# A change to a kernel

A Trainium2 kernel in raw Bass. Each change is traced through the code before it is run; then its result is given, and at the end why.

## The inputs

From the reference program:

~~~python
D_MODEL = 1024
BATCH = 1
SEQ = 256
DEPTH = 2
N_A_LAYERS = DEPTH // 2
N_B_LAYERS = DEPTH - N_A_LAYERS
N_DENSE = (DEPTH + 1) // 2
N_MOE = DEPTH // 2
CONV_WIDTH = 3
ATT_GROUPS = ((128, 1), (512, 4), (2048, 16))
N_GROUPS = len(ATT_GROUPS)
HEAD_DIM = 64
HEADS_PER_GROUP = D_MODEL // 128
ATT_WIDTH = HEADS_PER_GROUP * HEAD_DIM
BLK = 128
D_FF = 11 * D_MODEL // 4
N_EXPERTS = 8
TOP_K = 2
D_EXPERT = 7 * D_MODEL // 2
ALPHA = (2.0 * DEPTH) ** 0.25
BETA = (8.0 * DEPTH) ** -0.25
LN_EPS = 1e-5
kernel_name = "hybrid_shortconv_dilatedattn_moe_deepnorm"
_drawn_inputs = setup_inputs
def setup_inputs(seed: int = 0) -> dict:
    key = jax.random.key(seed)
    ks = jax.random.split(key, 16)
    D = D_MODEL
    def nrm(k, shape, fan_in, scale=1.0):
        return jax.random.normal(k, shape, jnp.float32) * (scale * fan_in ** -0.5)
    return {
        'x': jax.random.normal(ks[0], (BATCH, SEQ, D), jnp.float32),
        'a_w_in': nrm(ks[1], (N_A_LAYERS, D, 3 * D), D),
        'a_conv': nrm(ks[2], (N_A_LAYERS, CONV_WIDTH, D), CONV_WIDTH),
        'a_w_out': nrm(ks[3], (N_A_LAYERS, D, D), D, BETA),
        'kv_w': nrm(ks[4], (D, N_GROUPS * 2 * ATT_WIDTH), D),
        'b_w_q': nrm(ks[5], (N_B_LAYERS, D, N_GROUPS * ATT_WIDTH), D),
        'b_w_o': nrm(ks[6], (N_B_LAYERS, ATT_WIDTH, D), ATT_WIDTH, BETA),
        'ffn_w_gate': nrm(ks[7], (N_DENSE, D, D_FF), D),
        'ffn_w_up': nrm(ks[8], (N_DENSE, D, D_FF), D),
        'ffn_w_down': nrm(ks[9], (N_DENSE, D_FF, D), D_FF, BETA),
        'moe_w_router': nrm(ks[10], (N_MOE, D, N_EXPERTS), D),
        'moe_w_gate': nrm(ks[11], (N_MOE, N_EXPERTS, D, D_EXPERT), D),
        'moe_w_up': nrm(ks[12], (N_MOE, N_EXPERTS, D, D_EXPERT), D),
        'moe_w_down': nrm(ks[13], (N_MOE, N_EXPERTS, D_EXPERT, D), D_EXPERT, BETA),
        'ln_g': 1.0 + 0.02 * jax.random.normal(ks[14], (DEPTH, 2, D), jnp.float32),
        'ln_b': 0.02 * jax.random.normal(ks[15], (DEPTH, 2, D), jnp.float32),
    }
def setup_inputs(seed=0):
    import zlib
    import numpy as np
    out = dict(_drawn_inputs(seed))
    spreads = {}
    factors = {}
    for name, (base, spread) in spreads.items():
        noise = np.random.default_rng([zlib.crc32(name.encode()), seed]).standard_normal(out[name].shape)
        drawn = base * np.exp(spread * noise) if base else spread * noise
        out[name] = __import__('jax').numpy.asarray(drawn.astype(out[name].dtype))
    for name, factor in factors.items():
        out[name] = (out[name] * factor).astype(out[name].dtype)
    return out
~~~

## The kernel

This version passes the check below. Parts that the changes do not touch are left out, as marked.

~~~python
from contextlib import ExitStack
import concourse.bass as bass
from concourse import mybir
F32 = mybir.dt.float32
F32R = mybir.dt.float32r
I32 = mybir.dt.int32
BF16 = mybir.dt.bfloat16
ALU = mybir.AluOpType
ACT = mybir.ActivationFunctionType
AX_X = mybir.AxisListType.X
P = 128
BANK = 512
# ... lines 13 to 16 left out
class Chain:
    def __init__(self, eng, sem):
        self.eng, self.sem, self.n = eng, sem, 0
    def link(self, ins):
        ins.then_inc(self.sem, 1)
        self.n += 1
        self.eng.wait_ge(self.sem, self.n)
def hybrid_trunk(nc, x, a_w_in, a_conv, a_w_out, kv_w, b_w_q, b_w_o, ffn_w_gate, ffn_w_up, ffn_w_down,
                 moe_w_router, moe_w_gate, moe_w_up, moe_w_down, ln_g, ln_b, tables, out):
    _, SEQ, D = x.shape
# ... lines 27 to 30 left out
    E = moe_w_gate.shape[1]
# ... lines 32 to 36 left out
    NG = b_w_q.shape[2] // AW
    TT = SEQ // P
    KD = D // P
    HALF = D // BANK
    CH = 512
    CT = CH // P
    QI = 256
    assert TT == 2 and KD == 8 and HALF == 2 and CW == 3 and H == 8 and NG == 3 and E == 8
    assert KD * QI == ITEM and 2 * D == ITEM
    NCA = D // CH
    NFULL = F // CH
    assert F - NFULL * CH == QI
    NC = FE // CH
    assert NC * CH == FE and NC % 2 == 1
# ... lines 51 to 56 stand in the diff
        def sem(name):
            return ctx.enter_context(nc.semaphore(name))
        raw = sb("raw", [P, RAW, ITEM])
        wh = sb("wh", [P, SPLIT, ITEM], F32R)
        wl = sb("wl", [P, SPLIT, ITEM], F32R)
        tok = sb("tok", [P, TT, D])
        chh = sb("chh", [P, KD, SEQ], F32R)
        chl = sb("chl", [P, KD, SEQ], F32R)
        parts = sb("parts", [P, 2, ITEM], F32R)
        res = sb("res", [P, TT, D])
        gb = sb("gb", [P, 2, D])
        tab = sb("tab", [P, 9, P])
        NPAR = (8 + CW) * KD
        pcol = sb("pcol", [P, NPAR])
        zero = sb("zero", [P, BANK], BF16)
        ones = sb("ones", [P, P])
        wr = sb("wr", [P, KD, E])
        flag = sb("flag", [P, 1], I32)
        stats = sb("stats", [P, TT, HALF, 6])
        mv = sb("mv", [P, TT, 4])
        soft = sb("soft", [P, 2, 4])
        lg = sb("lg", [P, TT, E])
        pr = sb("pr", [P, TT, E])
        prio = sb("prio", [P, E])
        hot = sb("hot", [P, 2, TT, E])
# ... lines 82 to 90 stand in the diff
        def view(size, fresh=False):
            if fresh:
                cut[0] = 0
            a = arena[:, cut[0]:cut[0] + size]
            cut[0] += size
            assert cut[0] <= 12288
            return a
        prow = arena[:, 12288 - P:]
        UPAD = SEQ + CW - 1
        gateB = view(CT * SEQ, True).rearrange("p (c t) -> p c t", c=CT)
        gateC = view(CT * SEQ).rearrange("p (c t) -> p c t", c=CT)
        upad = view(CT * UPAD).rearrange("p (c t) -> p c t", c=CT)
        conv = view(CT * SEQ).rearrange("p (c t) -> p c t", c=CT)
        mixh = parts[:, 0, :].rearrange("p (c t) -> p c t", c=KD)
# ... lines 105 to 119 left out
        pick = view(SEQ).rearrange("p (t s) -> p t s", t=TT)
# ... lines 121 to 123 left out
        ye = view(D)
        wsel = view(SEQ).rearrange("p (t s) -> p t s", t=TT)
        xeh = parts[:, 0, 0:KD * P].rearrange("p (k s) -> p k s", k=KD)
        xel = parts[:, 1, 0:KD * P].rearrange("p (k s) -> p k s", k=KD)
        hTh = parts[:, 0, KD * P:KD * P + 2 * CH].rearrange("p (b n) -> p b n", b=2)
        hTl = parts[:, 1, KD * P:KD * P + 2 * CH].rearrange("p (b n) -> p b n", b=2)
        masks = tab[:, 0:6, :].rearrange("p (g k) s -> p g k s", k=2)
        ident = tab[:, 6, :]
        tri = tab[:, 7, :]
        slots = tab[:, 8, :]
        ps = ctx.enter_context(nc.psum_tensor("ps", [P, 8, BANK], F32))
        def banks(a, n):
            return ps[:, a:a + n, :].rearrange("p b n -> p (b n)")
        landed = [sem(f"landed{i}") for i in range(RAW)]
# ... lines 138 to 144 stand in the diff
        conv_ok = sem("conv_ok")
        rank_ok = sem("rank_ok")
        xT_ps = sem("xT_ps")
        chan_a, chan_d = sem("chan_act"), sem("chan_dve")
        ch_high, ch_low = sem("ch_high"), sem("ch_low")
        gate_sb = sem("gate_sb")
        u_read = sem("u_read")
        mixT_ok = sem("mixT_ok")
        res_ok = sem("res_ok")
        var_ok, dev_ok = sem("var_ok"), sem("dev_ok")
        mix_part = sem("mix_part")
        norm_ok = sem("norm_ok")
        tok_ok = sem("tok_ok")
        silu_ok, hid_ok = sem("silu_ok"), sem("hid_ok")
# ... lines 159 to 165 left out
        log_ps, rank_ps = sem("log_ps"), sem("rank_ps")
# ... lines 167 to 169 left out
        pick_ok = sem("pick_ok")
# ... lines 171 to 173 left out
        xe_ps, xe_high, xe_ok = sem("xe_ps"), sem("xe_high"), sem("xe_ok")
# ... lines 175 to 182 left out
        x_d = x[0].rearrange("(t p) d -> p t d", p=P)
# ... lines 184 to 193 left out
        class Phase:
# ... lines 195 to 198 left out
            def done(self, k, rnd=0):
                return rnd * self.per + (self.start + k)
            def landed(self, k, rnd=0):
                return rnd * (16 * (self.per // RAW)) + 16 * ((self.start + k) // RAW + 1)
# ... lines 203 to 210 left out
        dense_z = Phase(7)
        qkv_w = Phase(6, NG)
        att_o = Phase(2)
        ORDER = [("gate", 0), ("up", 0)]
        for c in range(1, NC):
            ORDER += [("gate", c), ("up", c), ("down", c - 1)]
        ORDER += [("down", NC - 1)]
        expert_w = Phase(PER_EXPERT, 2 * E)
        AT = {what: 2 * n for n, what in enumerate(ORDER)}
        @block.sync
        def _(sp):
            def load(phase, k, view_, src, rnd=0):
                if not isinstance(rnd, int) or phase.done(k, rnd) >= RAW:
# ... lines 224 to 231 stand in the diff
            for i in range(NCA):
                for part in range(3):
                    for q in range(2):
                        load(conv_w, 2 * part + q, as_cols, cols(a_w_in[0], part * D + i * CH + q * QI), i)
            for q in range(4):
                load(conv_o, q, as_rows, rows(a_w_out[0], q * 2 * P))
            for q in range(2):
                load(dense_0, q, as_cols, cols(ffn_w_gate[0], q * QI))
            with sp.Fori(0, NFULL - 1) as i:
                for q in range(2):
                    load(dense_w, q, as_cols, cols(ffn_w_up[0], i * CH + q * QI), i)
                for q in range(2):
                    load(dense_w, 2 + q, as_cols, cols(ffn_w_gate[0], i * CH + (CH + q * QI)), i)
# ... lines 245 to 254 left out
            with sp.Fori(0, NG) as g:
# ... lines 256 to 263 left out
            def expert(j, e):
                wg, wu, wd = (w[0][bass.ds(e, 1)].rearrange("o a b -> (o a) b") for w in (moe_w_gate, moe_w_up, moe_w_down))
                for n, (part, c) in enumerate(ORDER):
                    for q in range(2):
                        if part == "down":
                            load(expert_w, 2 * n + q, as_rows, rows(wd, c * CH + q * 2 * P), j)
                        else:
                            load(expert_w, 2 * n + q, as_cols, cols(wg if part == "gate" else wu, c * CH + q * QI), j)
            with sp.Fori(0, E) as j:
                expert(j, j)
            sp.wait_ge(flag_ok, 1)
            over = sp.value_load(flag[0:1, 0:1], min_val=0, max_val=1)
            with sp.If(over > 0):
                with sp.Fori(E, 2 * E) as j:
                    expert(j, j - E)
            with sp.Else():
                sp.nop()
            for t in range(TT):
                for h in range(HALF):
                    d = slice(h * BANK, (h + 1) * BANK)
                    sp.wait_ge(fin_ok, HALF * t + h + 1)
                    sp.dma_start(out_d[:, t, d], res[:, t, d]).then_inc(stored, 16)
            sp.wait_ge(stored, 16 * TT * HALF)
        @block.gpsimd
        def _(pool):
# ... lines 289 to 294 stand in the diff
                    pool.wait_ge(tok_ok, 2 * n)
                for v, vec in enumerate((ln_g, ln_b)):
                    pool.dma_start(gb[:, v, :], vec[n // 2, n % 2:n % 2 + 1, :].to_broadcast([P, D])).then_inc(gb_in, 16)
                if n == 3:
                    break
                pool.wait_ge(gb_in, 32 * (n + 1))
                pool.wait_ge(xT_ps, HALF * TT * (n + 2))
                for v, op in enumerate((ALU.mult, ALU.add)):
                    if v:
                        pool.wait_ge(tok_ok, 2 * n + 1)
                    pool.tensor_tensor(tok[:], tok[:], gb[:, v:v + 1, :].to_broadcast([P, TT, D]), op).then_inc(tok_ok, 1)
        @block.tensor
        def _(pe):
            def piece(phase, k, rnd=0):
# ... lines 309 to 314 stand in the diff
                pe.matmul(out, sh, mh, start=start, stop=False)
                pe.matmul(out, sh, ml, start=False, stop=False)
                return pe.matmul(out, sl, mh, start=False, stop=stop)
            def turn_stream(t, h):
                for k in range(h * KD // HALF, (h + 1) * KD // HALF):
                    last = pe.transpose(banks(2 + 2 * t, 2)[:, k * P:(k + 1) * P], tok[:, t, k * P:(k + 1) * P], ident)
                last.then_inc(xT_ps, 1)
            def chan_cols(bank, phase, places, rnd=0):
                for q, n in enumerate(places):
                    hi, lo = (as_cols(w) for w in piece(phase, n, rnd))
                    for i in range(QI // P):
                        o = banks(bank, 2)[:, (2 * q + i) * SEQ:(2 * q + i + 1) * SEQ]
                        c = slice(i * P, (i + 1) * P)
# ... lines 328 to 331 left out
            def rows_part(w, stationary, i, t, h, start, stop):
                c, d = slice(t * P, (t + 1) * P), slice(h * BANK, (h + 1) * BANK)
                return product(ps[:, 4 + 2 * t + h, :], [a[:, c] for a in stationary], [a[:, i, d] for a in w], start, stop)
            def tok_rows(phase, places, stationary, start, rnd=0, first=0):
                for q, n in enumerate(places):
                    w = [as_rows(a) for a in piece(phase, n, rnd)]
# ... lines 338 to 347 left out
                        for q, m in enumerate(places):
                            if len(ws) <= q:
                                ws.append([as_rows(a) for a in piece(phase, m)])
                            if (t, h, q) == (TT - 1, HALF - 1, 1):
                                turn_normalised(n, 0)
                            for i in range(2):
                                last = rows_part(ws[q], [a[:, first + 2 * q + i, :] for a in stationary], i, t, h,
                                                 start and q == 0 and i == 0, q == 1 and i == 1)
                            if (t, h) == (TT - 1, HALF - 1):
                                last.then_inc(pieces, 1)
                        if (t, h) != (TT - 1, HALF - 1):
                            last.then_inc(mix_part, 1)
            def turn_normalised(n, t):
# ... lines 361 to 371 stand in the diff
            pe.wait_ge(ch_low, 2 * TT)
            with pe.Fori(0, NCA) as i:
                for part, bank in enumerate((0, 6, 2)):
                    if part == 1:
                        pe.wait_ge(mixT_ok, i + 1)
                    chan_cols(bank, conv_w, (2 * part, 2 * part + 1), i)
                pe.wait_ge(gate_sb, i * 2 + 1)
            pe.wait_ge(gate_sb, NCA * 2)
            for i in range(NCA):
                pe.wait_ge(mixT_ok, i + 2)
                if i < NCA - 1:
                    tok_rows(conv_o, (2 * i, 2 * i + 1), (mixh, mixl), i == 0, first=i * CT)
# ... lines 384 to 390 stand in the diff
            for b in range(4):
                pe.matmul(ps[:, 4 + b, :], zero[:, 0:P], zero[:], start=True, stop=False)
            chan_cols(0, dense_0, (0, 1))
            hidT = (hidh, hidl)
            with pe.Fori(0, NFULL - 1) as i:
                chan_cols(2, dense_w, (0, 1), i)
                pe.wait_ge(silu_ok, i + 1)
                chan_cols(0, dense_w, (2, 3), i)
                pe.wait_ge(hid_ok, i + 1)
                tok_rows(dense_w, (4, 5), hidT, False, i)
            chan_cols(2, dense_z, (0, 1))
            pe.wait_ge(silu_ok, NFULL)
            chan_cols(0, dense_z, (2,))
# ... lines 404 to 409 left out
            with pe.Fori(0, NG) as g:
# ... lines 411 to 413 left out
                for q in range(2):
                    hi, lo = (as_cols(w) for w in piece(qkv_w, 4 + q, g))
                    for t in range(TT):
                        c = slice(t * P, (t + 1) * P)
                        for k in range(KD):
                            last = product(ps[:, 4 + t, q * QI:(q + 1) * QI], (chh[:, k, c], chl[:, k, c]),
# ... lines 420 to 446 left out
            def outputs(n):
# ... lines 448 to 453 left out
                for g in range(NG):
                    for k in range(w):
                        j = g * w + k
                        c = g * AW + (2 * pair + h) * HD
                        last = pe.matmul(ps[HD * h:HD * h + HD, 6 + m % 2, 0:P], val[:, k, c:c + HD],
                                         probT[:, n % 2, j * P:(j + 1) * P], start=(j == 0), stop=(j == NG * w - 1))
                last.then_inc(o_ps, 1)
            N = len(units)
            for n in range(N + 3):
                if n < N:
                    scores(n)
                if 2 <= n < N + 2:
                    turn_probs(n - 2)
                if n >= 3:
                    outputs(n - 3)
# ... lines 469 to 474 stand in the diff
                pe.wait_ge(chan_d, TT * 3 + t + 1)
                pe.wait_ge(chan_a, TT * 3 + t + 1)
                for k in range(KD):
# ... lines 478 to 489 stand in the diff
                    for t in range(TT):
# ... lines 491 to 497 stand in the diff
                        for k in range(KD):
                            last = product(ps[:, 2 * (c % 2) + part, q * QI:(q + 1) * QI], (xeh[:, k, :], xel[:, k, :]),
                                           (hi[:, k, :], lo[:, k, :]), k == 0, k == KD - 1)
                        last.then_inc(pieces, 1)
                def turn_hid(c):
                    pe.wait_ge(ehid, j * NC + c + 1)
                    for i in range(CT):
                        last = pe.transpose(ps[:, 6, i * P:(i + 1) * P], hid[:, i * P:(i + 1) * P], ident)
                    last.then_inc(ht_ps, 1)
                def down(c):
                    pe.wait_ge(ht_ok, j * NC + c + 1)
                    for q in range(2):
                        hi, lo = (as_rows(w) for w in piece(expert_w, AT["down", c] + q, j))
                        for i in range(2):
                            n = 2 * q + i
                            b = slice(n * P, (n + 1) * P)
                            for h in range(HALF):
                                d = slice(h * BANK, (h + 1) * BANK)
# ... lines 516 to 522 stand in the diff
                    gate_up(c, 0)
                    if c:
                        turn_hid(c - 1)
                    gate_up(c, 1)
                    if c:
                        down(c - 1)
                    if c == 2:
                        pe.wait_ge(wsel_ok, j + 1)
                        for t in range(TT):
# ... lines 532 to 543 stand in the diff
                                         start=True, stop=True)
                    last.then_inc(comb_ps, 1)
# ... lines 546 to 561 stand in the diff
        def _(act):
            G, B = 0, 4 * KD
            def round_piece(phase, k, rnd=0):
                act.wait_ge(landed[phase.raw(k)], phase.landed(k, rnd))
                if not isinstance(rnd, int) or phase.done(k, rnd) >= SPLIT:
                    act.wait_ge(pieces, phase.done(k + 1 - SPLIT, rnd))
                act.copy(wh[:, phase.split(k), :], raw[:, phase.raw(k), :]).then_inc(high_ok, 1)
            def chan_tile(n, t):
                c = slice(t * P, (t + 1) * P)
                src = ps[:, 3 + 2 * t, :].rearrange("p (k t) -> p k t", t=P)
                act.wait_ge(xT_ps, HALF * (TT * n + t) + 2)
                if n == 0:
                    act.copy(chan[:, 4:8, c], src).then_inc(chan_a, 1)
                else:
# ... lines 576 to 587 left out
            def scale_rows(n, t):
# ... lines 589 to 591 left out
                for h in range(HALF):
                    d = slice(h * BANK, (h + 1) * BANK)
                    act.activation(tok[:, t, d], res[:, t, d], ACT.Identity, scale=mv[:, t, 2:3],
# ... lines 595 to 610 left out
            with act.Fori(0, NCA) as i:
# ... lines 612 to 634 left out
            with act.Fori(0, NFULL - 1) as i:
# ... lines 636 to 646 left out
            with act.Fori(0, NG) as g:
# ... lines 648 to 664 left out
                act.wait_ge(pT_ps, n + 1)
                if n >= 2:
                    act.wait_ge(o_ps, n - 1)
                act.copy(probT[:, n % 2, 0:w], banks(4, 2)[:, 0:w]).then_inc(pT_ok, 1)
            round_piece(expert_w, 0)
            for n in range(TT * H + 2):
                if n < TT * H:
                    exp_unit(n)
                if n >= 2:
                    copy_probs(n - 2)
            normalise(2, expert_w, 1)
            act.wait_ge(lgap_ok, 1)
            act.activation(gate2[:, 1, :], gate2[:, 0, :], ACT.Exp).then_inc(lexp_ok, 1)
# ... lines 678 to 684 stand in the diff
                        silu(j, 0)
                    if part == "down" and c < NC - 1 and n % 2 == 0:
                        silu(j, c + 1)
                        round_hid(j, c)
                    if n == AT["down", 2]:
                        act.wait_ge(wT_ps, j + 1)
# ... lines 691 to 698 stand in the diff
                act.copy(ye[:, 0:BANK], ps[:, 4, :]).then_inc(ye_ok, 1)
            def silu(j, c):
                act.wait_ge(pieces, expert_w.done(AT["gate", c] + 2, j))
                act.activation(sg[:, c % 2, :], ps[:, 2 * (c % 2), :], ACT.Silu).then_inc(esilu, 1)
            def round_hid(j, c):
                act.wait_ge(ht_ps, j * NC + c + 1)
# ... lines 705 to 721 stand in the diff
                act.wait_ge(var_ok, TT * 3 + t + 1)
                act.activation(mv[:, t, 2:3], mv[:, t, 1:2], ACT.Sqrt).then_inc(dev_ok, 1)
        @block.vector
        def _(dve):
            chain = Chain(dve, dve_steps)
            G, B, C = 0, 4 * KD, 8 * KD
            def rest_piece(phase, k, rnd=0):
                dve.wait_ge(high_ok, phase.done(k + 1, rnd))
                s = phase.split(k)
                dve.tensor_tensor(wl[:, s, :], raw[:, phase.raw(k), :], wh[:, s, :].bitcast(F32),
                                  ALU.subtract).then_inc(low_ok, 1)
            def chan_tile(n, t):
                c = slice(t * P, (t + 1) * P)
                src = ps[:, 2 + 2 * t, :].rearrange("p (k t) -> p k t", t=P)
# ... lines 736 to 738 left out
                else:
                    for k in range(4):
                        m = (n - 1) * KD + k
                        last = dve.tensor_scalar(chan[:, k, c], src[:, k, :], pcol[:, G + m:G + m + 1],
                                                 pcol[:, B + m:B + m + 1], ALU.mult, ALU.add)
# ... lines 744 to 752 left out
            def variance(t, last):
                chain.link(last)
                chain.link(dve.bn_aggr(mv[:, t, 0:2], stats[:, t, :, :]))
                dve.tensor_scalar(mv[:, t, 1:2], mv[:, t, 1:2], EPS, None, ALU.add).then_inc(var_ok, 1)
            def scales(n, t):
                dve.wait_ge(dev_ok, TT * n + t + 1)
                chain.link(dve.reciprocal(mv[:, t, 2:3], mv[:, t, 2:3]))
                dve.tensor_scalar(mv[:, t, 3:4], mv[:, t, 0:1], mv[:, t, 2:3], -1.0, ALU.mult, ALU.mult).then_inc(res_ok, 1)
            def residual(n, done, phase, k):
                if n:
                    dve.wait_ge(tok_ok, 2 * n)
                for t in range(TT):
                    for h in range(HALF):
# ... lines 766 to 770 left out
                        chain.link(dve.scalar_tensor_tensor(out=res[:, t, d], in0=tok[:, t, d], scalar=ALPHA,
                                                            in1=ps[:, 4 + 2 * t + h, :], op0=ALU.mult, op1=ALU.add))
# ... lines 773 to 777 left out
                rest_piece(phase, k)
# ... lines 779 to 782 left out
            dve.tensor_copy(pcol[:], ps[:, 0, 0:NPAR]).then_inc(par_done, 1)
            dve.memset(soft[:], 0.0).then_inc(v_ok, 1)
            for k in range(2):
                rest_piece(conv_w, k)
            def taps(w, i, c):
                return pcol[:, bass.ds(i * CT + (C + w * KD + c), 1)]
            with dve.Fori(0, NCA) as i:
                for k in range(2, 8):
                    rest_piece(conv_w, k, i)
                dve.wait_ge(pieces, conv_w.done(6, i))
                dve.wait_ge(gate_sb, i * 2 + 2)
                dve.tensor_tensor(upad[:, :, CW - 1:], banks(2, 2).rearrange("p (c t) -> p c t", c=CT), gateC,
                                  ALU.mult).then_inc(u_read, 1)
                dve.wait_ge(u_read, i + 1)
                for c in range(CT):
                    last = dve.tensor_scalar(conv[:, c, :], upad[:, c, 0:SEQ], taps(0, i, c), None, ALU.mult)
                last.then_inc(conv_ok, 1)
                for w in range(1, CW):
                    dve.wait_ge(conv_ok, i * CW + w)
                    for c in range(CT):
                        last = dve.scalar_tensor_tensor(out=conv[:, c, :], in0=upad[:, c, w:w + SEQ], scalar=taps(w, i, c),
                                                        in1=conv[:, c, :], op0=ALU.mult, op1=ALU.add)
                    last.then_inc(conv_ok, 1)
                dve.wait_ge(conv_ok, i * CW + CW)
                dve.tensor_tensor(conv, conv, gateB, ALU.mult).then_inc(msplit, 1)
# ... lines 808 to 812 left out
            rest_piece(conv_o, 2)
            rest_piece(conv_o, 3)
            rest_piece(dense_0, 0)
            residual(0, conv_o.done(4), dense_0, 1)
            def hidden(i, w, done, at=0):
# ... lines 818 to 820 left out
                dve.tensor_tensor(sgd[:, 0:w], banks(2, 2)[:, 0:w], sgd[:, 0:w], ALU.mult).then_inc(hsplit, 1)
# ... lines 822 to 825 left out
            rest_piece(dense_w, 0)
            rest_piece(dense_w, 1)
            with dve.Fori(0, NFULL - 1) as i:
                rest_piece(dense_w, 2, i)
                rest_piece(dense_w, 3, i)
                hidden(i, CT * SEQ, dense_w.done(2, i))
                for k in range(4, 8):
                    rest_piece(dense_w, k, i)
            rest_piece(dense_z, 2)
            rest_piece(dense_z, 3)
            hidden(NFULL - 1, CT * SEQ, dense_z.done(2))
            rest_piece(dense_z, 4)
            rest_piece(dense_z, 5)
            hidden(NFULL, QI // P * SEQ, dense_z.done(4), at=CT * SEQ)
            rest_piece(dense_z, 6)
            rest_piece(dense_z, 7)
            residual(1, dense_z.done(7), dense_z, 8)
            with dve.Fori(0, NG) as g:
                for k in range(2, 8):
                    rest_piece(qkv_w, k, g)
                dve.wait_ge(pieces, qkv_w.done(6, g))
                dve.tensor_copy(val[:, :, bass.ds(g * AW, AW)], ps[:, 4:4 + TT, :]).then_inc(v_ok, 1)
            def maximum(n):
# ... lines 849 to 856 left out
                chain.link(dve.tensor_tensor_reduce(out=dst, in0=src, in1=m, scale=1.0, scalar=-3.0e38,
                                                    op0=ALU.add, op1=ALU.max, accum_out=soft[:, n % 2, 0:1]))
                dve.tensor_scalar(soft[:, n % 2, 1:2], soft[:, n % 2, 0:1], -SCALE, None, ALU.mult).then_inc(max_ok, 1)
            def divide(n):
                w = NG * ((n // 2 % 2) + 1) * P
                dve.wait_ge(exp_ok, n + 1)
                chain.link(dve.reciprocal(soft[:, n % 2, 3:4], soft[:, n % 2, 2:3]))
                dve.tensor_scalar(masked[n % 4][:, 0:w], masked[n % 4][:, 0:w], soft[:, n % 2, 3:4], None,
                                  ALU.mult).then_inc(prob_ok, 1)
            def keep_outputs(m):
                dve.wait_ge(o_ps, 2 * m + 2)
                t = m % TT
                c = slice(t * P, (t + 1) * P)
                src = ps[:, 6 + m % 2, 0:P]
                chain.link(dve.tensor_copy(atth[:, m // TT, c], src))
# ... lines 872 to 877 stand in the diff
                if 1 <= n <= N:
                    divide(n - 1)
                if n >= 4 and (n - 4) % 2 == 1:
                    keep_outputs((n - 4) // 2)
            residual(2, att_o.done(2), expert_w, 1)
            dve.wait_ge(log_ps, 1)
            dve.tensor_copy(lg[:], ps[:, 0, 0:TT * E].rearrange("p (t e) -> p t e", t=TT))
            chain.link(dve.tensor_scalar(prio[:], slots[:, 0:E], -1.0, float(P), ALU.mult, ALU.add))
            for choice in range(2):
                chain.link(dve.tensor_reduce(top[:, choice, :], lg[:], AX_X, ALU.max))
                for t in range(TT):
                    last = dve.scalar_tensor_tensor(out=pr[:, t, :], in0=lg[:, t, :], scalar=top[:, choice, t:t + 1],
                                                    in1=prio[:], op0=ALU.is_equal, op1=ALU.mult)
                chain.link(last)
                chain.link(dve.tensor_reduce(pm[:], pr[:], AX_X, ALU.max))
                for t in range(TT):
                    last = dve.tensor_scalar(hot[:, choice, t, :], pr[:, t, :], pm[:, t:t + 1], None, ALU.is_equal)
                chain.link(last)
                if choice == 0:
# ... lines 897 to 918 stand in the diff
                                             ALU.is_equal, ALU.mult)
                last.then_inc(done, 1)
            picker(pick, 0, sel, pick_ok)
            chain.link(dve.tensor_reduce(peak[:], ps[:, 1, 2 * E:3 * E], AX_X, ALU.max))
            chain.link(dve.tensor_scalar(flag[:], peak[:], float(P), None, ALU.is_gt))
            dve.wait_ge(tok_ok, 2 * 3)
            dve.tensor_scalar(res[:], tok[:], ALPHA, None, ALU.mult).then_inc(comb_ok, 1)
            dve.engine_nop().then_inc(flag_ok, 1)
            def rest_xe(n):
# ... lines 928 to 934 stand in the diff
                                      ALU.subtract).then_inc(ht_ok, 1)
                def hidden(c):
                    dve.wait_ge(esilu, j * NC + c + 1)
                    dve.wait_ge(pieces, expert_w.done(AT["up", c] + 2, j))
                    dve.tensor_tensor(hid, ps[:, 2 * (c % 2) + 1, :], sg[:, c % 2, :], ALU.mult).then_inc(ehid, 1)
                for n in range(2, PER_EXPERT):
# ... lines 941 to 947 stand in the diff
                        if n == AT["up", h] + 4:
# ... lines 949 to 979 stand in the diff
                for h in range(HALF):
                    last = half_rows(t, h)
                variance(t, last)
                dve.wait_ge(gb_in, 32 * 4)
                chain.link(dve.scalar_tensor_tensor(out=res[:, t, :], in0=res[:, t, :], scalar=mv[:, t, 0:1],
                                                    in1=gb[:, 0, :], op0=ALU.subtract, op1=ALU.mult))
                dve.wait_ge(dev_ok, TT * 3 + t + 1)
                chain.link(dve.reciprocal(mv[:, t, 2:3], mv[:, t, 2:3]))
                for h in range(HALF):
                    d = slice(h * BANK, (h + 1) * BANK)
                    dve.scalar_tensor_tensor(out=res[:, t, d], in0=res[:, t, d], scalar=mv[:, t, 2:3], in1=gb[:, 1, d],
                                             op0=ALU.mult, op1=ALU.add).then_inc(fin_ok, 1)
def launch_tables(P, window_spans):
# ... lines 993 to 1007 left out
def kernel(**inputs):
# ... lines 1009 to 1018 left out
    tables = launch_tables(128, ((128, 1), (128, 4), (128, 16)))
    arrays["tables_dram"] = tables
    args.append(nc.dram_tensor("tables_dram", tables.shape, _mybir.dt.float32, kind="ExternalInput").ap())
# ... lines 1022 to 1025 left out
~~~

## The check

Each version is built for the chip and then run in the instruction-level simulator with its race detector on. The run must end, and the outputs must be finite and agree with the reference within bounds. A version can fail by a data race, a semaphore race, a deadlock, NaN or inf, wrong values, a read of memory that it has not written, or a refusal by the build. The simulator fills memory that was never written with NaN and refuses most reads of bytes that still belong to an earlier tile.

## Change 1, to the kernel above

~~~diff
--- before.py
+++ after.py
@@ -51,6 +51,7 @@
     PER_EXPERT = 6 * NC
     assert PER_EXPERT % RAW == 0 and RAW % SPLIT == 0
     SCALE = HD ** -0.5
+    WARM = (10, 10, 14, 14, 16)
     with ExitStack() as ctx:
         def sb(name, shape, dt=F32):
             return ctx.enter_context(nc.sbuf_tensor(name, shape, dt))
@@ -82,9 +83,9 @@
         top = sb("top", [P, 2, TT])
         pm = sb("pm", [P, TT])
         gate2 = sb("gate2", [P, 4, TT])
-        sel = sb("sel", [P, E + 1, TT])
-        comb = sb("comb", [P, E + 1, TT])
-        rank = sb("rank", [P, E + 1, TT])
+        sel = sb("sel", [P, E, TT])
+        comb = sb("comb", [P, E, TT])
+        rank = sb("rank", [P, E, TT])
         peak = sb("peak", [P, 1])
         arena = sb("arena", [P, 12288])
         cut = [0]
@@ -138,7 +139,8 @@
         high_ok = sem("high_ok")
         low_ok = sem("low_ok")
         pieces = sem("pieces")
-        x_in, tab_in, par_in, gb_in, wr_in = (sem(n) for n in ("x_in", "tab_in", "par_in", "gb_in", "wr_in"))
+        tab_in, par_in, mask_in, gb_in, wr_in = (sem(n) for n in ("tab_in", "par_in", "mask_in", "gb_in", "wr_in"))
+        x_in = [sem(f"x_in{t}") for t in range(TT)]
         const_set = sem("const_set")
         dve_steps = sem("dve_steps")
         par_t, par_done = sem("par_t"), sem("par_done")
@@ -224,8 +226,9 @@
                     sp.wait_ge(low_ok, phase.done(k + 1 - RAW, rnd))
                 s = phase.raw(k)
                 sp.dma_start(view_(raw[:, s, :]), src).then_inc(landed[s], 16)
-            sp.dma_start(tab[:], tables.rearrange("n p s -> p n s")).then_inc(tab_in, 16)
-            sp.dma_start(tok[:], x_d).then_inc(x_in, 16)
+            sp.dma_start(tab[:, 6:9, :], tables[6:9].rearrange("n p s -> p n s")).then_inc(tab_in, 16)
+            for t in range(TT):
+                sp.dma_start(tok[:, t, :], x_d[:, t, :]).then_inc(x_in[t], 16)
             sp.dma_start(prow[0:4 * KD, :], ln_g.rearrange("l n (k p) -> (l n k) p", p=P)).then_inc(par_in, 16)
             sp.dma_start(prow[4 * KD:8 * KD, :], ln_b.rearrange("l n (k p) -> (l n k) p", p=P)).then_inc(par_in, 16)
             sp.dma_start(prow[8 * KD:(8 + CW) * KD, :], a_conv[0].rearrange("w (k p) -> (w k) p", p=P)).then_inc(par_in, 16)
@@ -289,6 +292,7 @@
             pool.memset(zero[:], 0.0).then_inc(const_set, 1)
             pool.memset(ones[:], 1.0).then_inc(const_set, 1)
             pool.wait_ge(pieces, conv_w.done(2))
+            pool.dma_start(tab[:, 0:6, :], tables[0:6].rearrange("n p s -> p n s")).then_inc(mask_in, 16)
             pool.dma_start(wr[:], moe_w_router[0].rearrange("(k p) e -> p k e", p=P)).then_inc(wr_in, 16)
             for n in range(4):
                 if n:
@@ -309,6 +313,9 @@
                 pe.wait_ge(low_ok, phase.done(k + 1, rnd))
                 s = phase.split(k)
                 return wh[:, s, :], wl[:, s, :]
+            def keep_warm(n):
+                for _ in range(n):
+                    pe.matmul(ps[:, 1, :], zero[:, 0:P], zero[:], start=True, stop=True)
             def product(out, stationary, moving, start, stop):
                 sh, sl = stationary
                 mh, ml = moving
@@ -361,11 +368,14 @@
                 for h in range(HALF):
                     pe.wait_ge(norm_ok, HALF * (TT * n + t) + h + 1)
                     turn_stream(t, h)
+            pe.wait_ge(const_set, 1)
+            keep_warm(WARM[0])
             pe.wait_ge(tab_in, 16)
-            pe.wait_ge(x_in, 16)
             for t in range(TT):
+                pe.wait_ge(x_in[t], 16)
                 for h in range(HALF):
                     turn_stream(t, h)
+            keep_warm(WARM[1])
             pe.wait_ge(par_in, 48)
             pe.transpose(ps[:, 0, 0:NPAR], prow[0:NPAR, :], ident[0:NPAR, 0:NPAR]).then_inc(par_t, 1)
             pe.wait_ge(par_done, 1)
@@ -384,7 +394,9 @@
                 else:
                     last_rows(0, conv_o, (2 * i, 2 * i + 1), (mixh, mixl), i == 0, first=i * CT)
             def after_norm(n):
+                keep_warm(WARM[2])
                 turn_normalised(n, 1)
+                keep_warm(WARM[3])
                 pe.wait_ge(ch_low, 2 * TT * (n + 2))
             after_norm(0)
             pe.wait_ge(const_set, 2)
@@ -469,6 +481,7 @@
             pe.wait_ge(o_ok, H // 2 * TT)
             pe.wait_ge(max_ok, N)
             last_rows(2, att_o, (0, 1), (atth, attl), True)
+            keep_warm(WARM[2])
             turn_normalised(2, 1)
             pe.wait_ge(wr_in, 16)
             for t in range(TT):
@@ -478,12 +491,13 @@
                     last = pe.matmul(ps[:, 0, t * E:(t + 1) * E], chan[:, k, t * P:(t + 1) * P], wr[:, k, :],
                                      start=(k == 0), stop=(k == KD - 1))
             last.then_inc(log_ps, 1)
+            keep_warm(WARM[4])
             pe.wait_ge(sel_ok, 1)
-            pe.matmul(ps[:, 1, 0:E], tri, sel[:, 0:E, 0], start=True, stop=True)
-            pe.matmul(ps[:, 1, E:2 * E], tri, sel[:, 0:E, 1], start=True, stop=False)
-            pe.matmul(ps[:, 1, E:2 * E], ones[:], sel[:, 0:E, 0], start=False, stop=True)
-            pe.matmul(ps[:, 1, 2 * E:3 * E], ones[:], sel[:, 0:E, 0], start=True, stop=False)
-            pe.matmul(ps[:, 1, 2 * E:3 * E], ones[:], sel[:, 0:E, 1], start=False, stop=True).then_inc(rank_ps, 1)
+            pe.matmul(ps[:, 1, 0:E], tri, sel[:, :, 0], start=True, stop=True)
+            pe.matmul(ps[:, 1, E:2 * E], tri, sel[:, :, 1], start=True, stop=False)
+            pe.matmul(ps[:, 1, E:2 * E], ones[:], sel[:, :, 0], start=False, stop=True)
+            pe.matmul(ps[:, 1, 2 * E:3 * E], ones[:], sel[:, :, 0], start=True, stop=False)
+            pe.matmul(ps[:, 1, 2 * E:3 * E], ones[:], sel[:, :, 1], start=False, stop=True).then_inc(rank_ps, 1)
             pe.wait_ge(tok_ok, 2 * 3)
             def gather():
                 for k in range(KD):
@@ -491,7 +505,7 @@
                         last = pe.matmul(banks(2, 2)[:, k * P:(k + 1) * P], tok[:, t, k * P:(k + 1) * P],
                                          pick[:, t, :], start=(t == 0), stop=(t == TT - 1))
                 last.then_inc(xe_ps, 1)
-            def expert(j, rnd):
+            def expert(j, final=False):
                 def gate_up(c, part):
                     for q in range(2):
                         hi, lo = (as_cols(w) for w in piece(expert_w, AT[("gate", "up")[part], c] + q, j))
@@ -516,7 +530,7 @@
                                 last = product(ps[:, 4 + h, :], (hTh[:, c % 2, b], hTl[:, c % 2, b]),
                                                (hi[:, i, d], lo[:, i, d]), c == 0 and n == 0, c == NC - 1 and n == CT - 1)
                         last.then_inc(pieces, 1)
-                pe.wait_ge(xe_ok, j + 1 + rnd)
+                pe.wait_ge(xe_ok, j + 1)
                 for c in range(NC):
                     if c == 1:
                         pe.wait_ge(comb_ok, j * 2 + 1)
@@ -532,12 +546,14 @@
                             last = pe.transpose(ps[:, 7, t * P:(t + 1) * P], wsel[:, t, :], ident)
                         last.then_inc(wT_ps, 1)
                 turn_hid(NC - 1)
-                pe.wait_ge(pick_ok, j + 2 + rnd)
-                gather()
+                if not final:
+                    pe.wait_ge(pick_ok, j + 2)
+                    gather()
                 down(NC - 1)
                 pe.wait_ge(ye_ok, j * 2 + 2)
                 pe.wait_ge(wT_ok, j + 1)
-                pe.wait_ge(xe_ok, j + 2 + rnd)
+                if not final:
+                    pe.wait_ge(xe_ok, j + 2)
                 for t in range(TT):
                     for h in range(HALF):
                         last = pe.matmul(ps[:, 2 * t + h, :], back[:, t * P:(t + 1) * P], ye[:, h * BANK:(h + 1) * BANK],
@@ -546,16 +562,18 @@
                 pe.wait_ge(comb_ok, j * 2 + 2)
             pe.wait_ge(pick_ok, 1)
             gather()
-            with pe.Fori(0, E) as j:
-                expert(j, 0)
+            with pe.Fori(0, E - 1) as j:
+                expert(j)
+            expert(E - 1, final=True)
             pe.wait_ge(flag_ok, 1)
             over = pe.value_load(flag[0:1, 0:1], min_val=0, max_val=1)
             with pe.If(over > 0):
-                pe.wait_ge(pick_ok, E + 2)
+                pe.wait_ge(pick_ok, E + 1)
                 pe.wait_ge(comb_ok, 2 * E + 1)
                 gather()
-                with pe.Fori(E, 2 * E) as j:
-                    expert(j, 1)
+                with pe.Fori(E, 2 * E - 1) as j:
+                    expert(j)
+                expert(2 * E - 1, final=True)
             with pe.Else():
                 pe.nop()
         @block.scalar
@@ -678,7 +696,7 @@
             def round_xe(n):
                 act.wait_ge(xe_ps, n)
                 act.copy(xeh, banks(2, 2).rearrange("p (k s) -> p k s", k=KD)).then_inc(xe_high, 1)
-            def expert(j, rnd, last=False):
+            def expert(j, final=False):
                 for n in range(2, PER_EXPERT):
                     part, c = ORDER[n // 2]
                     if n == AT["gate", 1]:
@@ -691,8 +709,8 @@
                         act.copy(back, ps[:, 7, 0:SEQ]).then_inc(wT_ok, 1)
                     round_piece(expert_w, n, j)
                 round_hid(j, NC - 1)
-                round_xe(j + 2 + rnd)
-                if not last:
+                if not final:
+                    round_xe(j + 2)
                     for n in range(2):
                         round_piece(expert_w, PER_EXPERT + n, j)
                 act.wait_ge(pieces, expert_w.done(PER_EXPERT, j))
@@ -705,17 +723,17 @@
                 act.copy(hTh[:, c % 2, :], ps[:, 6, :]).then_inc(ht_high, 1)
             round_xe(1)
             with act.Fori(0, E - 1) as j:
-                expert(j, 0)
-            expert(E - 1, 0, last=True)
+                expert(j)
+            expert(E - 1, final=True)
             act.wait_ge(flag_ok, 1)
             over = act.value_load(flag[0:1, 0:1], min_val=0, max_val=1)
             with act.If(over > 0):
                 for n in range(2):
                     round_piece(expert_w, n, E)
-                round_xe(E + 2)
+                round_xe(E + 1)
                 with act.Fori(E, 2 * E - 1) as j:
-                    expert(j, 1)
-                expert(2 * E - 1, 1, last=True)
+                    expert(j)
+                expert(2 * E - 1, final=True)
             with act.Else():
                 act.nop()
             for t in range(TT):
@@ -872,6 +890,7 @@
                 dve.tensor_tensor(attl[:, m // TT, c], src, atth[:, m // TT, c].bitcast(F32), ALU.subtract).then_inc(o_ok, 1)
             N = H * TT
             rest_piece(expert_w, 0)
+            dve.wait_ge(mask_in, 16)
             for n in range(N + 4):
                 if n < N:
                     maximum(n)
@@ -897,22 +916,20 @@
                     chain.link(dve.scalar_tensor_tensor(out=lg[:], in0=hot[:, 0, :, :], scalar=-3.0e38, in1=lg[:],
                                                         op0=ALU.mult, op1=ALU.add))
             dve.tensor_tensor(gate2[:, 0, :], top[:, 1, :], top[:, 0, :], ALU.subtract).then_inc(lgap_ok, 1)
-            dve.memset(sel[:, E:E + 1, :], 0.0)
-            dve.memset(rank[:, E:E + 1, :], 0.0)
-            dve.tensor_tensor(sel[:, 0:E, :], hot[:, 0, :, :].rearrange("p t e -> p e t"),
+            dve.tensor_tensor(sel[:, :, :], hot[:, 0, :, :].rearrange("p t e -> p e t"),
                               hot[:, 1, :, :].rearrange("p t e -> p e t"), ALU.add).then_inc(sel_ok, 1)
             dve.wait_ge(lexp_ok, 1)
             chain.link(dve.tensor_scalar(gate2[:, 3, :], gate2[:, 1, :], 1.0, None, ALU.add))
             chain.link(dve.reciprocal(gate2[:, 2, :], gate2[:, 3, :]))
             chain.link(dve.tensor_tensor(gate2[:, 3, :], gate2[:, 1, :], gate2[:, 2, :], ALU.mult))
             for t in range(TT):
-                last = dve.tensor_scalar(comb[:, 0:E, t], hot[:, 0, t, :], gate2[:, 2, t:t + 1], None, ALU.mult)
+                last = dve.tensor_scalar(comb[:, :, t], hot[:, 0, t, :], gate2[:, 2, t:t + 1], None, ALU.mult)
             chain.link(last)
             for t in range(TT):
-                dve.scalar_tensor_tensor(out=comb[:, 0:E, t], in0=hot[:, 1, t, :], scalar=gate2[:, 3, t:t + 1],
-                                         in1=comb[:, 0:E, t], op0=ALU.mult, op1=ALU.add)
+                dve.scalar_tensor_tensor(out=comb[:, :, t], in0=hot[:, 1, t, :], scalar=gate2[:, 3, t:t + 1],
+                                         in1=comb[:, :, t], op0=ALU.mult, op1=ALU.add)
             dve.wait_ge(rank_ps, 1)
-            chain.link(dve.tensor_copy(rank[:, 0:E, :], ps[:, 1, 0:TT * E].rearrange("p (t e) -> p e t", t=TT)))
+            chain.link(dve.tensor_copy(rank[:, :, :], ps[:, 1, 0:TT * E].rearrange("p (t e) -> p e t", t=TT)))
             def picker(dst, e, values, done):
                 for t in range(TT):
                     last = dve.tensor_scalar(dst[:, t, :], slots, rank[:, bass.ds(e, 1), t], values[:, bass.ds(e, 1), t],
@@ -928,7 +945,7 @@
                 dve.wait_ge(xe_high, n)
                 dve.tensor_tensor(xel, banks(2, 2).rearrange("p (k s) -> p k s", k=KD), xeh.bitcast(F32),
                                   ALU.subtract).then_inc(xe_ok, 1)
-            def expert(j, e, rnd, last=False):
+            def expert(j, e, final=False):
                 def rest_hid(c):
                     dve.wait_ge(ht_high, j * NC + c + 1)
                     dve.tensor_tensor(hTl[:, c % 2, :], ps[:, 6, :], hTh[:, c % 2, :].bitcast(F32),
@@ -941,7 +958,8 @@
                     part, c = ORDER[n // 2]
                     if n == 3:
                         picker(wsel, e, comb, wsel_ok)
-                        picker(pick, e + 1, sel, pick_ok)
+                        if not final:
+                            picker(pick, e + 1, sel, pick_ok)
                     if n % 2 == 0 and part == "down" and c < NC - 1:
                         rest_hid(c)
                     for h in range(NC):
@@ -949,31 +967,32 @@
                             hidden(h)
                     rest_piece(expert_w, n, j)
                 rest_hid(NC - 1)
-                rest_xe(j + 2 + rnd)
-                if not last:
-                    for n in range(2):
-                        rest_piece(expert_w, PER_EXPERT + n, j)
+                if not final:
+                    rest_xe(j + 2)
+                    rest_piece(expert_w, PER_EXPERT, j)
                 dve.wait_ge(pieces, expert_w.done(PER_EXPERT, j))
                 dve.tensor_copy(ye[:, BANK:D], ps[:, 5, :]).then_inc(ye_ok, 1)
+                if not final:
+                    rest_piece(expert_w, PER_EXPERT + 1, j)
                 for t in range(TT):
                     dve.wait_ge(comb_ps, j * 2 + t + 1)
                     dve.tensor_tensor(res[:, t, :], banks(2 * t, 2), res[:, t, :], ALU.add).then_inc(comb_ok, 1)
                 dve.wait_ge(comb_ok, j * 2 + 3)
             rest_xe(1)
             with dve.Fori(0, E - 1) as j:
-                expert(j, j, 0)
-            expert(E - 1, E - 1, 0, last=True)
+                expert(j, j)
             over = dve.value_load(flag[0:1, 0:1], min_val=0, max_val=1)
+            expert(E - 1, E - 1, final=True)
             with dve.If(over > 0):
                 dve.tensor_scalar(rank[:], rank[:], -float(P), None, ALU.add).then_inc(rank_ok, 1)
                 dve.wait_ge(rank_ok, 1)
                 picker(pick, 0, sel, pick_ok)
                 for n in range(2):
                     rest_piece(expert_w, n, E)
-                rest_xe(E + 2)
+                rest_xe(E + 1)
                 with dve.Fori(E, 2 * E - 1) as j:
-                    expert(j, j - E, 1)
-                expert(2 * E - 1, E - 1, 1, last=True)
+                    expert(j, j - E)
+                expert(2 * E - 1, E - 1, final=True)
             with dve.Else():
                 dve.nop()
             for t in range(TT):
~~~

### Trace

1. Hunks in order.
 - `WARM` holds five counts.
 - `sel`, `comb`, `rank` shrink from E+1 to E rows.
 - `x_in` becomes a list with one semaphore per t; `mask_in` is new.
 - SP loads `tab[:, 6:9, :]` and splits the `tok` load in two. Pool loads `tab[:, 0:6, :]` on `mask_in`.
 - `keep_warm(n)` writes PSUM bank 1 from `zero`, and is called at the start, after the x transposes, in `after_norm`, after the attention output and after the router logits.
 - The rank matmuls use `sel[:, :, t]`.
 - PE, ACT and DVE `expert` lose `rnd` and gain `final`, which skips the next pick, gather and xe split. Overflow counts drop by one.
 - DVE waits for `mask_in`, drops two memsets, moves one `rest_piece` after the `ye` copy, and moves `value_load` before the last expert.

2. First warm block. It reads `zero`, so is `zero` written? `pool.memset(zero[:], 0.0).then_inc(const_set, 1)` is Pool's first printed increment of `const_set`, and PE executes `pe.wait_ge(const_set, 1)`. Could the memset of `ones` supply that 1? The Trainium skill gives each Q7 core a strict FIFO and completion only when all eight are done. A core reaches `ones` after its share of `zero`, so `zero` completes first. The operands are bf16 [128,128] and [128,512] from SBUF, with a 512-column fp32 output: one bank, legal.

3. Startup use of bank 1. `turn_stream` writes `banks(2 + 2 * t, 2)`, so banks 2 to 5. The parameter transpose writes bank 0, and DVE reads `ps[:, 0, 0:NPAR]`. Blocks 0 and 1 touch only bank 1. The later `chan_cols(0, ...)` follows on the same PE queue, and the skill says matmuls complete in program order. Closed.

4. `after_norm(0)`. Bank 1 last held half of the conv gate in banks 0 and 1. Could ACT still be reading it? `pe.wait_ge(gate_sb, NCA * 2)` with NCA=2 needs 4, both gate copies of both rounds, before `conv_o` starts. The other active readers are on the residual banks 4 to 7 and the transposed banks 2 to 5. No collision.

5. `after_norm(1)`. D_FF=2816, so NFULL=5 and the remainder is 256. `pe.wait_ge(silu_ok, NFULL)` requires the five full gate reads. Then `chan_cols(0, dense_z, (2,))` has q=0 and i=0,1, columns 0 to 511, which is bank 0 only. Thus the last reader of bank 1 is covered even without the left-out waits that follow. Each warm matmul has `start=True`, which clears the written bits of bank 1 in every quadrant; is a group open there? The accumulating groups are in banks 4 to 7. Closed.

6. Warm after attention. Could DVE still be reading scores in bank 1? `pe.wait_ge(max_ok, N)` stands before `last_rows(2, ...)`. `maximum` links its reducing read before the operation that increments `max_ok`, so all N score reads are complete. The exponential's lines are left out; `divide` scales `masked`, the copy that the reduce writes to `dst`. Whether the exponential reads that SBUF copy is not printed, but `masked` is its evident operand. After the logits, DVE reads bank 0 while the warm writes bank 1. The rank matmuls then overwrite bank 1 in PE order, and DVE waits for `rank_ps`.

7. Split loads. `tok[:, 0, :]` is read after `x_in[0]` reaches 16 and `tok[:, 1, :]` after `x_in[1]` does. Each semaphore has one DMA, so 16 means all landed. The DVE residual reads `tok` only after PE work that follows both waits. `ident`, `tri` and `slots` are rows 6, 7 and 8, all inside the `tab_in` transfer. `masks` is `tab[:, 0:6, :]`; its reader `maximum` comes after `dve.wait_ge(mask_in, 16)`. Does anything gate that DMA in a circle? It waits for `conv_w.done(2)`, a condition from the first conv pieces. There is no cycle. The destination steps partitions in dim 0, and the last dimension is contiguous.

8. Row E removal. In the first pass the `pick` picker inside `expert` uses e+1. At e=0 it uses row 1, at e=3 row 4, at e=6 row 7. At e=7 `if not final` skips it. In the overflow loop j=8..14 gives j-E+1 = 1..7, and j=15 is final. No access reaches row 8. `sel`, `comb` and `rank` are fully written by their `[:, :, ...]` writes before use, so the removed memsets covered only removed bytes.

9. First-pass counts, E=8. The initial pick and gather bring `pick_ok` and `xe_ps` to 1. At j=0 DVE makes the second pick, PE waits `pick_ok` 2, ACT does `round_xe(2)`, DVE does `rest_xe(2)`, and PE waits `xe_ok` 2. At j=3 all use 5. At j=6 all use 8. At j=7 PE enters on `xe_ok` 8, which exists, and no engine does a ninth. All three engines mark j=7 final.

10. Overflow counts. DVE's `picker(pick, 0, ...)` makes 9 and PE waits `E + 1` = 9. The gather makes `xe_ps` 9, and `round_xe(E + 1)` and `rest_xe(E + 1)` match. `expert(8)` waits `xe_ok` 9 and uses 10 for the next; j=11 uses 13, j=14 uses 16, and j=15 enters on 16. The reuse of `pick` follows `rest_xe(8)`, which follows the last gather. The gather's banks 2 and 3 are guarded by `comb_ok` 17 = 1 + 2*8.

11. Removed `xe_ok` wait in the final expert. It protected banks 2 and 3 before the combine matmuls. Who now reads them? NC=7. The c=5 gate and up use banks 2 and 3, and c=6 uses 0 and 1. In the c=6 trip, `turn_hid(5)` waits `ehid` `j*7+6`, after `hidden(5)` read bank 3, itself after `esilu` for bank 2. `turn_hid(6)` waits `j*7+7`, covering banks 0 and 1. With no gather there is no xe reader. `ye_ok` and `wT_ok` still guard the combine's SBUF inputs. Closed.

12. Combine and next expert. At j=0 the combines take `comb_ok` from 1 to 3. PE leaves on 2, so bank 0/1 reads are complete, and at the next c=1 it waits for 3 before writing banks 2 and 3. These are unchanged and still consistent for integer j=7: 15, 16, 17.

13. Moved `rest_piece`. Non-final DVE order is piece 42, wait for 42 pieces, copy `ye`, piece 43, combine. Does PE need piece 43 before giving the 42-piece count? `down(6)` uses pieces 40 and 41. ACT rounds pieces 42 and 43 before its own `ye` copy, as before. DVE's `high_ok` wait for 43 therefore needs nothing from the coming DVE combine. PE needs 43 only in the next expert. The increments of `low_ok` remain in piece order. Can the raw slot be overwritten early? SP waits for `low_ok`, which comes only from the rest operation. No cycle or race follows.

14. Is the earlier DVE `value_load` safe? `flag` was written inside `chain.link`, which waits for completion, and nothing printed rewrites it before the branch. The last PE expert now has integer j=7; `phase.done` computes plain thresholds from it, as ACT and DVE already did. SP still loads 42 pieces for each of eight experts, and the consumers take 42 each.

15. Weighing: no printed access or count fails. The riskiest new access is the warm write to bank 1 after attention, closed by `pe.wait_ge(max_ok, N)`. Next is the final combine into banks 2 and 3, closed by the `ehid` wait in `turn_hid`. Residual risk lies in left-out bank users. The forecast is a pass.

Verdict before the run: it passes the check (chance of passing: 91 in 100).

### Result

The version passed the check.

## Why change 1 passed

A near version deadlocked:

~~~text
DeadlockException: Deadlock detected!
simulate(): machine quiescent with 7 timeline(s) still parked — deadlock:
  Core 0: ACT waits for PE, PE waits for ACT.
  The program has branches, so an instruction said to be still to come may never run.
  Core 0: ACT is stuck at I-7473 (TensorCopy, kernel.py:698): xe_ps (Sem159) is 1 and must be >= 2. PE I-4815 (Matmult, kernel.py:505) would add 1, but comes 912 instructions after I-3842, where PE is stuck.
[cut]
~~~

From that version to this one (the hunks that bear on the fault; 11 others are left out):

~~~diff
--- before.py
+++ after.py
@@ -506,5 +506,5 @@
                                          pick[:, t, :], start=(t == 0), stop=(t == TT - 1))
                 last.then_inc(xe_ps, 1)
-            def expert(j, last=False):
+            def expert(j, final=False):
                 def gate_up(c, part):
                     for q in range(2):
@@ -547,5 +547,5 @@
                         last.then_inc(wT_ps, 1)
                 turn_hid(NC - 1)
-                if not last:
+                if not final:
                     pe.wait_ge(pick_ok, j + 2)
                     gather()
@@ -553,5 +553,5 @@
                 pe.wait_ge(ye_ok, j * 2 + 2)
                 pe.wait_ge(wT_ok, j + 1)
-                if not last:
+                if not final:
                     pe.wait_ge(xe_ok, j + 2)
                 for t in range(TT):
~~~

The easiest break is in PE's `expert`. Its c == 2 branch assigns `last = pe.transpose(ps[:, 7, ...])` in the function's own scope, before the branch that decides on the next gather. The passing line is `if not final:`, and no printed line rebinds `final`. So experts 0 to 6, and 8 to 14 in the overflow branch, run `pe.wait_ge(pick_ok, j + 2)` and `gather()`, and only the two calls with `final=True` skip them.

The near version named that parameter `last`. By `if not last:` it held a transpose instruction, which the test took as true, so PE emitted neither the gather nor the later `xe_ok` wait. This is Python scoping, read from the code.

The message agrees: ACT is parked in `round_xe` because `xe_ps` is 1 and must be >= 2. The 1 is the gather before the loop. The next gather that could increment comes 912 instructions after PE's stuck point, likely the one in the overflow branch. PE waits for ACT in turn, but the cut message does not show on which semaphore. ACT and DVE show no assignment to `last` in the bodies of their own `expert`, so their flags held.

With the gathers emitted, the counts agree: j=0 uses 2, j=6 uses 8, j=7 enters on 8, and the overflow starts at 9.

On a chip. No chip run of this version is shown, and a pass in the simulator leaves that open.

The trace in hindsight. The forecast was right. Steps 9 and 10 decided it: recounted, `pick_ok`, `xe_ps` and `xe_ok` reach 8 in the first pass and 9 at the overflow entry, as stated. They took for granted that the flag reaches its test unchanged; the trace never checked the reuse of `last` inside PE's `expert`, which is where the near version broke. Step 6 rested on left-out exponential lines and on an "evident operand", and step 5 set aside left-out waits. The pass settles both for the simulator's run only. Whether the check's inputs take the overflow branch is not shown, so the counts of step 10 rest on the code.

To carry over. When a change adds a boolean parameter to a function that builds instructions, check that the function's own body does not assign that name before the test; then recount the producer's increments against the other engines' waits.
